# Two mixing blocks with state-space scan, attention, mLSTM and feed-forward layers

A Trainium2 kernel in Tile, and a series of changes to it. Each change is traced through the code, then its result is given.

The kernel runs 256 tokens of width 2048 through two blocks. `gemm` multiplies activations by weights as three F32R products of high and low parts, accumulated in a PSUM tile `acc`. `Stream` brings weight pieces in on the sync queue, rounds them to `whi` on the scalar engine and subtracts them to `wlo` on the vector engine, a few units ahead of the matmuls. Scan, attention and gate work runs as generators that `tick` steps between units, and `defer` places single steps at a later tick. All buffers come from tagged pools whose slots and semaphores the framework assigns from the recorded reads and writes.

## The inputs

The reference program's inputs, by name, type and shape:

~~~text
x: float32 [1, 256, 2048]
ffn1_norm: float32 [1, 2048]
ffn1_w_gate: float32 [1, 2048, 5504]
ffn1_w_up: float32 [1, 2048, 5504]
ffn1_w_down: float32 [1, 5504, 2048]
mix_norm: float32 [1, 2048]
w_in: float32 [1, 2048, 4096]
ssm_log_dt: float32 [1, 64]
ssm_a_re: float32 [1, 64, 64]
ssm_a_im: float32 [1, 64, 64]
ssm_b_re: float32 [1, 64, 64, 16]
ssm_b_im: float32 [1, 64, 64, 16]
ssm_c_re: float32 [1, 64, 16, 64]
ssm_c_im: float32 [1, 64, 16, 64]
ssm_d: float32 [1, 64, 16]
ssm_w_glu: float32 [1, 1024, 1024]
ssm_b_glu: float32 [1, 1024]
ssm_out_norm: float32 [1, 1024]
attn_out_norm: float32 [1, 1024]
w_out: float32 [1, 2048, 2048]
ffn2_norm: float32 [1, 2048]
ffn2_w_gate: float32 [1, 2048, 5504]
ffn2_w_up: float32 [1, 2048, 5504]
ffn2_w_down: float32 [1, 5504, 2048]
final_norm: float32 [2048]
c_2: float32 [1, 2048]
ctx_2: float32 [1, 256, 2048]
c_ctx_2: float32 [2048]
w_mod_2: float32 [1, 2048, 6144]
b_mod_2: float32 [1, 6144]
w_in_2: float32 [1, 2048, 17440]
b_if_2: float32 [1, 32]
conv_w_2: float32 [1, 3, 2048]
conv_b_2: float32 [1, 2048]
mh_norm_w_2: float32 [1, 2048]
q_norm_w_2: float32 [1, 128]
k_norm_w_2: float32 [1, 128]
w_branch_a_2: float32 [1, 2048, 2048]
w_branch_b_2: float32 [1, 2048, 2048]
w_out_2: float32 [1, 2048, 2048]
ln_w_2: float32 [1, 2048]
ln_b_2: float32 [1, 2048]
~~~

## The kernel

This version passes the check below. Parts that the changes do not touch are left out, as marked.

~~~python
import math
from itertools import chain
import numpy as np
from concourse import mybir
import concourse.bass as bass
import concourse.tile as tile
F32 = mybir.dt.float32
F32R = mybir.dt.float32r
I32 = mybir.dt.int32
AF = mybir.ActivationFunctionType
OP = mybir.AluOpType
AX = mybir.AxisListType
PSUM = bass.MemoryType.PSUM
DRAM = bass.MemoryType.DRAM
P = 128
D = 2048
T = 256
FF = 5504
EPS = 1e-6
class Nul:
    def __getattr__(self, name):
        return self
    def __call__(self, *a, **k):
        return self
    def __getitem__(self, i):
        return self
    def __enter__(self):
        return self
    def __exit__(self, *a):
        return False
class Parts(tuple):
    pass
class Stream:
    RAW = 3
    HI = 4
    LO = 3
    def __init__(self, K, plan):
        self.K, self.plan = K, plan
        self.off, at = {}, {}
        for key in plan or []:
            if key not in self.off:
                name, k0, nk, n0, w = key
                self.off[key] = at.get(name, 0)
                at[name] = at.get(name, 0) + P * nk * w
        self.units = []
        for p, (name, k0, nk, n0, w) in enumerate(plan or []):
            step = self.step(w)
            for u in range(0, nk, step):
                self.units.append((p, u, min(step, nk - u), w))
        self.asked, self.cur = [], 0
        self.nd = self.nh = self.ns = 0
        self.raw, self.parts = {}, {}
    @staticmethod
    def step(w):
        return 4 if w <= 256 else 2
    def ask(self, key):
        if self.plan is None:
            self.asked.append(key)
        else:
            assert self.plan[len(self.asked)] == key, (key, self.plan[len(self.asked)])
            self.asked.append(key)
    def load(self, upto):
        K = self.K
        while self.nd < min(upto, len(self.plan)):
            key = self.plan[self.nd]
            name, k0, nk, n0, w = key
            r = K.raw.tile([P, 2048], F32, tag="raw", name="raw")
            src = K.a["w_" + name]
            ap = bass.AP(tensor=src.tensor, offset=src.offset + self.off[key], ap=[[nk * w, P], [1, nk * w]])
            K.nc.sync.dma_start(r[:, :nk * w], ap)
            self.raw[self.nd] = r
            self.nd += 1
    def round(self, upto):
        K = self.K
        while self.nh < min(upto, len(self.units)):
            p, u, nu, w = self.units[self.nh]
            if u == 0:
                self.load(p + self.RAW)
                self.raw.pop(p - 2, None)
            raw = self.raw[p][:, u * w:u * w + nu * w]
            hi = K.wpool.tile([P, 1024], F32R, tag="whi", name="whi", bufs=self.HI + 1)
            K.nc.scalar.activation(hi[:, :nu * w], raw, AF.Copy)
            self.parts[self.nh] = hi, raw, nu * w
            self.nh += 1
    def split(self, upto):
        K = self.K
        while self.ns < min(upto, len(self.units)):
            hi, raw, n = self.parts[self.ns]
            lo = K.wpool.tile([P, 1024], F32R, tag="wlo", name="wlo", bufs=self.LO + 1)
            K.nc.vector.tensor_sub(lo[:, :n], raw, hi[:, :n].bitcast(F32))
            self.parts[self.ns] = hi, lo
            self.ns += 1
    def unit(self):
        if self.plan is None:
            return Nul(), Nul()
        i = self.cur
        self.cur += 1
        self.round(i + 1 + min(self.HI, i + 1))
        self.split(i + 1 + min(self.LO, i + 1))
        return self.parts.pop(i)
class Core:
    def __init__(self, nc, tc, a, plan):
        self.nc, self.tc, self.a = nc, tc, a
        self.dry = plan is None
        self.stream = Stream(self, plan)
        self.now = 0
        self.later = []
        self.side = []
        self.load = 0.0
        self.share = 1350.0
    def pools(self, ctx):
        tp = lambda **k: ctx.enter_context(self.tc.tile_pool(**k))
# ... lines 113 to 121 left out
    def b8(self, name, shape=(P, 2048), dt=F32):
        return self.big.tile(list(shape), dt, tag="b8", name=name)
    def m4(self, name, shape=(P, 1024), dt=F32):
        return self.mid.tile(list(shape), dt, tag="m4", name=name)
    def t1(self, name, shape=(P, 256), dt=F32):
        return self.sm.tile(list(shape), dt, tag="t1", name=name, bufs=6)
    def t2(self, name, shape=(P, 514), dt=F32):
        return self.sm.tile(list(shape), dt, tag="t2", name=name, bufs=3)
    def s(self, name, shape, dt=F32, bufs=4):
        return self.sm.tile(list(shape), dt, tag=name, name=name, bufs=bufs)
    def c(self, name, shape, dt=F32):
        return self.con.tile(list(shape), dt, tag=name, name=name)
    def ps(self, name="tp", shape=(P, 512)):
        return self.tps.tile(list(shape), F32, tag="tp", name=name)
    def defer(self, ticks, fn):
        self.later.append([self.now + ticks, fn])
    def spawn(self, gen, first=False):
        task = [self.now, gen, False]
        self.side.insert(0 if first else len(self.side), task)
        return task
    def step(self, task):
        try:
            r = next(task[1])
        except StopIteration:
            task[2] = True
            self.side.remove(task)
            return 0.0
        cost, lag = r if isinstance(r, tuple) else (r, 0)
        task[0] = self.now + lag
        return cost
    def tick(self):
        self.now += 1
        due = [l for l in self.later if l[0] <= self.now]
        self.later = [l for l in self.later if l[0] > self.now]
        for _, fn in due:
            fn()
        self.load = max(0.0, self.load - self.share)
        for task in list(self.side):
            while not task[2] and task[0] <= self.now and self.load < self.share:
                self.load += self.step(task)
# ... lines 162 to 166 left out
    def finish(self, *tasks):
        while not all(task[2] for task in tasks):
            self.now += 1
            for task in tasks:
                if not task[2]:
                    self.step(task)
    def gemm(self, form, name, kts, n0, w, xT, evac, early=False):
        nc = self.nc
        acc = self.accp.tile([P, 2, 512], F32, tag="acc", name="acc")
        i, nK = 0, len(kts)
        while i < nK:
            ks = kts[i:i + (2 if early and i < 4 else 4)]
            self.stream.ask((name, ks[0], len(ks), n0, w))
            step = self.stream.step(w)
            for u0 in range(0, len(ks), step):
                hi, lo = self.stream.unit()
                for j in range(min(step, len(ks) - u0)):
                    xh, xl = xT[ks[u0 + j]]
                    first, last = i == 0, i == nK - 1
                    wh, wl = hi[:, j * w:(j + 1) * w], lo[:, j * w:(j + 1) * w]
                    if form == "B":
                        for t in range(2):
                            ts = slice(t * 128, t * 128 + 128)
                            o = acc[:, t, :w]
                            nc.tensor.matmul(o, xh[:, ts], wh, start=first, stop=False)
                            nc.tensor.matmul(o, xh[:, ts], wl, start=False, stop=False)
                            nc.tensor.matmul(o, xl[:, ts], wh, start=False, stop=last)
                    else:
                        for n in range(w // 128):
                            ns = slice(n * 128, n * 128 + 128)
                            o = acc[:, n // 2, n % 2 * 256:n % 2 * 256 + 256]
                            sk = dict(skip_group_check=True)
                            nc.tensor.matmul(o, wh[:, ns], xh, start=first and n % 2 == 0, stop=False, **sk)
                            nc.tensor.matmul(o, wh[:, ns], xl, start=False, stop=False, **sk)
                            nc.tensor.matmul(o, wl[:, ns], xh, start=False, stop=last, **sk)
                    i += 1
                self.tick()
        evac(acc)
    def gemm_apart(self, name, kts, n0, w, xT, evac, mid, at):
        nc = self.nc
        acc = self.accp.tile([P, 2, 512], F32, tag="acc", name="acc")
        ops = []
        for i in range(0, len(kts), 4):
            ks = kts[i:i + 4]
            self.stream.ask((name, ks[0], len(ks), n0, w))
            for u0 in range(0, len(ks), 4):
                hi, lo = self.stream.unit()
                for j in range(4):
                    ws = slice(j * w, j * w + w)
                    xh, xl = xT[ks[u0 + j]]
                    ops += [(xh, hi[:, ws]), (xh, lo[:, ws]), (xl, hi[:, ws])]
        for t in range(2):
            for i, (x, z) in enumerate(ops):
                if t and i == at:
                    mid()
                nc.tensor.matmul(acc[:, t, :w], x[:, t * 128:t * 128 + 128], z, start=i == 0, stop=i == len(ops) - 1)
            evac(acc, t)
    def new_xT(self, n=16, name="xT"):
        out = {}
        for k0 in range(0, n, 8):
            h = self.b8(name + "h", (P, 8, 256), F32R)
            l = self.b8(name + "l", (P, 8, 256), F32R)
            for k in range(min(8, n - k0)):
                out[k0 + k] = Parts((h[:, k, :], l[:, k, :]))
                out[k0 + k].two = tuple(z[:, k:min(k + 2, 8), :] for z in (h, l))
        return out
    def to_xT(self, src, kts, xT, gain=None):
        nc = self.nc
        for i in range(0, len(kts), 2):
            pair = kts[i:i + 2]
            p = self.ps("tr")
            for j, kt in enumerate(pair):
# ... lines 239 to 250 left out
            for j, kt in enumerate(pair):
# ... lines 252 to 254 left out
                else:
                    nc.vector.scalar_tensor_tensor(lo, pj(j), gain(kt), hi.bitcast(F32), op0=OP.mult, op1=OP.subtract)
    def rsqrt(self, x, shape, name):
        v = self.nc.vector
        i = self.s(name + "i", shape, I32)
        y = self.s(name + "y", shape)
        t = self.s(name + "t", shape)
        v.tensor_scalar(i[:], x.bitcast(I32), 1, None, op0=OP.logical_shift_right)
        v.tensor_scalar(y[:].bitcast(I32), i[:], -1.0, float(0x5f3759df), op0=OP.mult, op1=OP.add)
        for _ in range(3):
            v.tensor_mul(t[:], y[:], y[:])
            v.scalar_tensor_tensor(t[:], t[:], -0.5, x, op0=OP.mult, op1=OP.mult)
            v.scalar_tensor_tensor(y[:], t[:], 1.5, y[:], op0=OP.add, op1=OP.mult)
        return y
def chunks(total, w=512):
    return [(n, min(w, total - n)) for n in range(0, total, w)]
class Norm:
    def __init__(self, K, name, n):
        self.K, self.name = K, name
        self.ss = K.s(name + "ss", (P, 2, n), bufs=1)
    def add(self, t, i, x):
        j = self.K.m4("junk", (P, 512))
        self.K.nc.scalar.activation(j[:], x, AF.Square, accum_out=self.ss[:, t, i:i + 1])
# ... lines 278 to 283 left out
    def done(self, width):
        K, m = self.K, self.mean(width)
        return K.rsqrt(m[:], (P, 2), self.name + "r")
def ffn(K, w, xT, rstd, h, finished, before_last=None):
# ... lines 288 to 292 left out
    G = {}
    def gate_up(b):
        start, width = blocks[b]
        G[b] = K.new_xT(8, "gT")
        for c0, cw in chunks(width):
# ... lines 298 to 300 left out
            def ev_gate(acc):
                for t in range(2):
                    nc.scalar.activation(sg[:, t, :cw], acc[:, t, :cw], AF.Silu, scale=rstd()[:, t:t + 1])
# ... lines 304 to 309 left out
            ks = [c0 // 128 + k for k in range(cw // 128)]
            def turn(g=g, ks=ks, c0=c0, Gb=G[b]):
                K.to_xT(lambda kt, t: g[:, t, kt * 128 - c0:kt * 128 - c0 + 128], ks, Gb)
            K.defer(2, turn)
# ... lines 314 to 316 left out
            def ev(acc):
                for t in range(2):
                    o = h[t][:, n0:n0 + nw]
                    nc.vector.scalar_tensor_tensor(o, acc[:, t, :nw], 0.5, o, op0=OP.mult, op1=OP.add)
                if b == nb - 1:
                    finished(i)
# ... lines 323 to 330 left out
MAGIC = 12582912.0
# ... lines 332 to 334 left out
TWO_PI = 6.283185307179586
# ... lines 336 to 352 left out
def ssm_prep(K):
# ... lines 354 to 400 left out
    o = K.dram.tile([2, P, 32, 32], F32, name="cfold")
# ... lines 402 to 417 left out
    K.rot = K.dram.tile([16, P, 1024], F32, name="rot")
# ... lines 419 to 438 left out
def mod_vectors(K):
# ... lines 440 to 446 left out
    K.gate = K.dram.tile([1, D], F32, name="gate")
# ... lines 448 to 458 left out
            def fetch(kt):
                if kt < 16:
                    raws[kt] = K.m4("mraw")
                    nc.sync.dma_start(raws[kt][:], a["w_mod"][kt * 128:kt * 128 + 128, n0:n0 + 1024])
# ... lines 463 to 502 left out
def ctx_norm(K):
    nc, v = K.nc, K.nc.vector
    K.cnorm = K.dram.tile([2, P, D], F32, name="cnorm")
# ... lines 506 to 522 left out
class TokenSquares:
    def __init__(self, K, name):
        self.K, self.name = K, name
        self.sum = None
    def add(self, x):
        K = self.K
# ... lines 529 to 542 left out
def ssm_states(K, uT):
    nc, v, a = K.nc, K.nc.vector, K.a
    B, C, E = {}, {}, {}
    def fetch(jp):
        if jp >= 16:
            return
        if jp % 2 == 0:
            kt = jp // 2
            B[kt] = K.t1("sB", (P, 2, 128))
            nc.gpsimd.dma_start(B[kt][:], a["s_b"][kt])
            C[kt] = K.t1("sC", (P, 2, 4, 32))
            for i in range(2):
                nc.gpsimd.dma_start(C[kt][:, i], K.cfold[i, :, 4 * kt:4 * kt + 4, :])
        E[jp] = K.m4("rot", (P, 2, 2, 256))
        nc.gpsimd.dma_start(E[jp][:].rearrange("p a b c -> p (a b c)"), K.rot[jp])
    def out(kt, ws):
        p = K.ps("sy")
        for ri in range(2):
            for j in range(4):
                q = 32 * j
                nc.tensor.matmul(p[q:q + 32, :256], C[kt][:, ri, j], ws[j // 2][:, ri, j % 2], start=ri == 0, stop=ri == 1,
                                 skip_group_check=True)
        v.scalar_tensor_tensor(uT[:, kt, :], uT[:, kt, :], K.ssd[:, kt:kt + 1], p[:, :256], op0=OP.mult, op1=OP.add)
    fetch(0)
    yield 0, 2
    ws = []
    for jp in range(16):
        kt, half = divmod(jp, 2)
        fetch(jp + 1)
        c, e = E[jp][:, 0], E[jp][:, 1]
        w, t = K.m4("ssw", (P, 2, 2, 256)), K.m4("sst", (P, 2, 2, 256))
        bs = [K.ps("bu", (P, 2, 256)) for j in range(2)]
        for ri in range(2):
            for j in range(2):
                q = 32 * (2 * half + j)
                nc.tensor.matmul(bs[j][:, ri], B[kt][q:q + 32, ri], uT[q:q + 32, kt, :], start=ri == 0, stop=True,
                                 skip_group_check=True)
        for j in range(2):
            b = bs[j]
            v.tensor_tensor(w[:, :, j], b[:], c[:, j][:, None, :].to_broadcast([P, 2, 256]), op=OP.mult)
            v.tensor_tensor(t[:, :, j], b[:], e[:, j][:, None, :].to_broadcast([P, 2, 256]), op=OP.mult)
            yield 1200
        v.tensor_sub(w[:, 0], w[:, 0], t[:, 1])
        v.tensor_add(w[:, 1], w[:, 1], t[:, 0])
        yield 1500
        for ri in range(2):
            for j in range(2):
                m = K.mag[:, 2 * jp + j:2 * jp + j + 1].to_broadcast([P, 256])
                v.tensor_tensor_scan(w[:, ri, j], m, w[:, ri, j], 0.0, op0=OP.mult, op1=OP.add)
            yield 1350
        if len(ws) == 2:
            out(kt - 1, ws)
            ws = []
        v.tensor_tensor(t[:, 0], c, w[:, 0], op=OP.mult)
        v.tensor_tensor(t[:, 1], e, w[:, 0], op=OP.mult)
        yield 1200
        v.tensor_tensor(w[:, 0], e, w[:, 1], op=OP.mult)
        v.tensor_tensor(w[:, 1], c, w[:, 1], op=OP.mult)
        yield 1200
        nc.gpsimd.tensor_add(w[:, 0], t[:, 0], w[:, 0])
        nc.gpsimd.tensor_sub(w[:, 1], w[:, 1], t[:, 1])
        del E[jp]
        ws.append(w)
        yield 100
    yield 0, 3
    out(7, ws)
    yield 300, 2
def ssm_gelu(K, uT, yT):
    nc, v = K.nc, K.nc.vector
    yT.update(K.new_xT(8, "yT"))
    for k in range(8):
        nc.scalar.activation(uT[:, k], uT[:, k], AF.Gelu_apprx_tanh)
        nc.scalar.activation(yT[k][0], uT[:, k], AF.Copy)
        v.tensor_sub(yT[k][1], uT[:, k], yT[k][0].bitcast(F32))
        if k % 2:
            yield 700
def attend1(K, qT, kT, vt, mix, sq):
    nc, v = K.nc, K.nc.vector
    COLS = (slice(0, 128), slice(128, 384))
    S, PT = {}, {}
    def scores(kt, e):
        r = slice(64 * e, 64 * e + 64)
        p = K.ps("ap")
        for t in range(2):
            nc.tensor.matmul(p[:, COLS[t]], qT[r, kt, t * 128:t * 128 + 128], kT[r, kt, :128 * (t + 1)], start=t == 0,
                             stop=True, skip_group_check=True)
        mx, den = K.s("amx", (P, 2)), K.s("aden", (P, 2))
        for t, cs in enumerate(COLS):
            v.tensor_tensor_reduce(S[kt][:, e, cs], p[:, cs], K.mask1[:, cs], 1.0, -3e38, OP.add, OP.max, mx[:, t:t + 1])
        v.tensor_scalar(mx[:], mx[:], -0.125, None, op0=OP.mult)
        for t, cs in enumerate(COLS):
            nc.scalar.activation(S[kt][:, e, cs], S[kt][:, e, cs], AF.Exp, bias=mx[:, t:t + 1], scale=0.125,
                                 accum_out=den[:, t:t + 1])
        yield 700, 1
        v.reciprocal(den[:], den[:])
        for t, cs in enumerate(COLS):
            nc.scalar.activation(S[kt][:, e, cs], S[kt][:, e, cs], AF.Copy, scale=den[:, t:t + 1])
        yield 160
    def turn(kt, e):
        if e == 0:
            PT[kt] = K.m4("aPT", (P, 2, 384))
        p = K.ps("apt")
        for i in range(3):
            o = slice(i * 128, i * 128 + 128)
            nc.tensor.transpose(p[:, o], S[kt][:, e, o], K.ident[:])
        nc.scalar.activation(PT[kt][:, e], p[:, :384], AF.Copy)
    def out(kt):
        x = PT.pop(kt)
        p = K.ps("ao")
        for s in range(2):
            for e in range(2):
                h = slice(128 * kt + 64 * e, 128 * kt + 64 * e + 64)
                o = p[64 * e:64 * e + 64]
                if s == 0:
                    nc.tensor.matmul(o[:, :256], vt[:, 0, h], x[:, e, 0:256], start=True, stop=False, skip_group_check=True)
                else:
                    nc.tensor.matmul(o[:, 128:256], vt[:, 1, h], x[:, e, 256:384], start=False, stop=True,
                                     skip_group_check=True)
        hi, lo = mix[kt]
        g = K.gain_attn[:, kt:kt + 1]
        nc.scalar.activation(hi, p[:, :256], AF.Copy, scale=g)
        v.scalar_tensor_tensor(lo, p[:, :256], g, hi.bitcast(F32), op0=OP.mult, op1=OP.subtract)
        sq.add(p[:, :256])
    for kt in range(10):
        if kt < 8:
            S[kt] = K.m4("aS", (P, 2, 384))
            yield from scores(kt, 0)
        if 0 <= kt - 2 < 8:
            out(kt - 2)
            yield 350, 0 if kt < 8 else 2
        if 0 <= kt - 1 < 8:
            turn(kt - 1, 0)
        if kt < 8:
            yield from scores(kt, 1)
        if 0 <= kt - 1 < 8:
            turn(kt - 1, 1)
            yield 0, 0 if kt < 7 else 2
def conv(K, acc, kts, y, scale):
    nc, v = K.nc, K.nc.vector
    for n, kt in enumerate(kts):
        x = acc[:, n // 2, n % 2 * 256:n % 2 * 256 + 256]
        w = lambda j: K.convw[:, j, kt:kt + 1]
        nc.scalar.activation(y[:, n], x, AF.Identity, scale=w(1), bias=w(3))
        v.scalar_tensor_tensor(y[:, n, 1:256], x[:, 0:255], w(0), y[:, n, 1:256], op0=OP.mult, op1=OP.add)
        v.scalar_tensor_tensor(y[:, n, 0:255], x[:, 1:256], w(2), y[:, n, 0:255], op0=OP.mult, op1=OP.add)
        yield 800
    nc.scalar.activation(y, y, AF.Silu)
    if scale:
        v.tensor_scalar(y, y, scale, None, op0=OP.mult)
    yield 700
DK = 128.0 ** -0.5
def ctx_columns(K, xT):
    nc, v = K.nc, K.nc.vector
    kx = list(range(16))
    K.ck = K.dram.tile([2, P, 1024], F32, name="ck")
    K.cv = K.dram.tile([2, P, 2048], F32, name="cv")
    K.cb = K.dram.tile([2, P, 1056], F32, name="cb")
# ... lines 700 to 713 left out
        def ev(acc):
            tasks.append(K.spawn(after(acc), first=True))
        K.gemm("T", "w_in_2", kx, 1024 + 512 * i, 512, xT, ev)
    def keep(dst, n0, w):
        def ev(acc):
            z = K.m4("ckeep", (P, 2, 512))
            nc.scalar.activation(z[:, :, :w], acc[:, :, :w], AF.Copy)
            for t in range(2):
                nc.gpsimd.dma_start(dst[t, :, n0:n0 + w], z[:, t, :w])
# ... lines 723 to 727 left out
    K.finish(*tasks)
def ctx_values(K, xT):
    nc = K.nc
    def ev(acc):
        z = K.m4("ckeep", (P, 2, 512))
        nc.scalar.activation(z[:], acc[:], AF.Copy)
        for t in range(2):
            nc.gpsimd.dma_start(K.cb[t, :, 544:1056], z[:, t])
    K.gemm("B", "w_in_2", list(range(16)), 4096 + 544, 512, xT, ev)
def ctx_again(K, xT):
    nc, v = K.nc, K.nc.vector
    for q in range(4):
# ... lines 740 to 749 left out
def next_norm(K, h, gain, name, xT, R, spill=None):
    N = Norm(K, name, 4)
# ... lines 752 to 779 left out
def block1(K):
    nc, v, a = K.nc, K.nc.vector, K.a
    kx = list(range(16))
    h = [K.b8(f"h{t}") for t in range(2)]
    constants(K)
    for n in range(4):
        for t in range(2):
            c = slice(n * 512, n * 512 + 512)
            nc.sync.dma_start(h[t][:, c], a["x"][t * 128:t * 128 + 128, c])
        if n < 3 and not K.dry:
            K.stream.load((2, 3, 3)[n])
    warm = K.s("warm", (P, 1), bufs=1)
    v.memset(warm[:], 0.0)
    nc.scalar.activation(warm[:], warm[:], AF.Copy)
    if not K.dry:
        K.stream.round(1)
        K.stream.split(1)
    xT = K.new_xT()
    N = Norm(K, "n1", 4)
    src = lambda kt, t: h[t][:, kt * 128:kt * 128 + 128]
    R = {}
    for n in range(4):
        turn = lambda n=n: K.to_xT(src, [4 * n + i for i in range(4)], xT, gain=K.gain(0))
        if n:
            K.defer(2 * n - 1, turn)
        else:
            turn()
        for t in range(2):
            K.defer(2 * n + 1, lambda n=n, t=t: N.add(t, n, h[t][:, n * 512:n * 512 + 512]))
    K.defer(8, lambda: R.update(n1=N.done(D)))
    K.share = 1060.0
    early = [K.spawn(chain(constants1(K), mod_vectors(K), ctx_norm(K), ssm_prep(K), mod_rows(K, (0, 1), (0, 1))))]
    K.hspill = K.dram.tile([2, P, D], F32, name="hspill")
# ... lines 813 to 821 left out
        def ev(acc):
            for q in range(2):
                o = dst[:, 4 * i + 2 * q:4 * i + 2 * q + 2, :]
                v.tensor_tensor(o, acc[:, q].rearrange("p (a b) -> p a b", a=2), R["rb"][:, None, :].to_broadcast([P, 2, 256]),
                                op=OP.mult)
# ... lines 827 to 833 left out
    K.cuT = K.dram.tile([P, 16, 256], F32, name="cuT")
# ... lines 835 to 854 left out
        def ev(acc):
            for t in range(2):
                nc.scalar.activation(vt[:, t, i * 512:i * 512 + 512], acc[:, t], AF.Copy, scale=r2[:, t:t + 1])
# ... lines 858 to 874 left out
    def add_to_h(rr, n0):
        def ev(acc):
            for t in range(2):
                o = h[t][:, n0:n0 + 512]
                v.scalar_tensor_tensor(o, acc[:, t], rr[:, t:t + 1], o, op0=OP.mult, op1=OP.add)
        return ev
    shift = {8 + k: x for k, x in mixA.items()}
    def attn_half(chunk):
        K.gemm("B", "w_out", [8 + k for k in range(8)], 512 * chunk, 512, shift, add_to_h(rA, 512 * chunk))
# ... lines 884 to 906 left out
        def ev(acc):
            tasks.append(K.spawn(glu_out(acc, i), first=True))
# ... lines 909 to 914 left out
    fin = next_norm(K, h, K.gain(2), "n3", xT3, R)
    for i, n0 in enumerate(range(0, D, 512)):
        def ev(acc):
            add_to_h(rS, n0)(acc)
            fin(i)
        K.gemm("B", "w_out", list(range(8)), n0, 512, mixS, ev)
    return h, xT3, R
def affine(K, p, kt, row, dst):
    hi, lo = dst[kt].two
    x = K.t2("aff", (P, 2, 256))
    for j in range(2):
        scale, shift = (K.modT[:, row, i, kt + j:kt + j + 1] for i in (1, 0))
        K.nc.scalar.activation(x[:, j], p[:, j * 256:j * 256 + 256], AF.Identity, scale=scale, bias=shift)
    K.nc.scalar.activation(hi, x[:], AF.Copy)
    K.nc.vector.tensor_sub(lo, x[:], hi.bitcast(F32))
    return x
NQ, NV, NIF, NOA, NZA, NQB, NZB, NGA, NGB = 0, 2048, 4096, 5152, 7200, 9248, 11296, 13344, 15392
ALPHA = 2.0 ** 0.25
def log_sigmoid(K, x, sh, out):
    v = K.nc.vector
    y, t, p = (K.s("ls" + q, sh, bufs=1) for q in "ytp")
    v.scalar_tensor_tensor(t[:], x, -1.0, x, op0=OP.mult, op1=OP.min)
    exp_exact(K, t[:], sh, "e", y[:])
    yield 3000
# ... lines 939 to 947 left out
    v.scalar_tensor_tensor(out, p[:], -2.0, t[:], op0=OP.mult, op1=OP.add)
def gate_rows(K, raw, m0):
    nc, v = K.nc, K.nc.vector
    g = K.s("gg", (P, 2, 32), bufs=1)
# ... lines 952 to 982 left out
def rows_to_cols(K, rows, name):
    nc = K.nc
    out = K.s(name, (P, 2, 2, 8), bufs=1)
    p = K.ps("rc")
    for t in range(2):
        for d in range(2):
            o = (t * 2 + d) * 8
            nc.tensor.transpose(p[:, o:o + 8], rows[:, d, t * 128:t * 128 + 128], K.ident[0:8, 0:8])
    nc.vector.tensor_copy(out[:].rearrange("p t d h -> p (t d h)"), p[:, :32])
    return out
def ctx_post(K):
# ... lines 994 to 1011 left out
    for d in range(2):
        nc.tensor.matmul(p[:, d * 8:d * 8 + 8], K.m0[:, d:d + 1].to_broadcast([8, P]), K.ident[0:8, 0:8], start=True, stop=True)
    v.tensor_copy(K.m0c[:].rearrange("p d h -> p (d h)"), p[:, :16])
    K.C0 = K.dram.tile([8, P, 2, 257], F32, name="C0")
    for h in range(8):
# ... lines 1017 to 1022 left out
        nc.gpsimd.memset(x[:, :, 256:258], 1.0)
        for t in range(2):
            nc.gpsimd.dma_start(x[:, t, 0:256], K.cv[t, :, h * 256:h * 256 + 256])
        yield 0, 2
        if h % 4 == 0:
            nc.scalar.activation(kh[:], k[:], AF.Copy)
            yield 0, 1
            v.tensor_sub(kl[:], k[:], kh[:].bitcast(F32))
            yield 1100
        for d in range(2):
            yh, yl = (K.t2(n, (P, 2, 258), F32R) for n in ("cph", "cpl"))
            for t in range(2):
                nc.scalar.activation(yh[:, t], x[:, t], AF.Copy, scale=wT[:, t, d, h:h + 1])
            yield 0, 1
            for t in range(2):
# ... lines 1038 to 1052 left out
    K.kbT = K.dram.tile([P, 4, 256], F32, name="kbT")
# ... lines 1054 to 1079 left out
def key_norm(K, x, cs, outT, n0):
# ... lines 1081 to 1100 left out
    yield 0
def query_prep(K, c, x, qT):
    nc, v = K.nc, K.nc.vector
    r = head_rms(K, x, "hr")
# ... lines 1105 to 1122 left out
def attend2(K, lane, lanes, qT, kT, va):
    nc, v = K.nc, K.nc.vector
    def parts(x, hi, lo):
        nc.scalar.activation(hi, x, AF.Copy)
        v.tensor_sub(lo, x, hi.bitcast(F32))
    for g in range(lane, 4, lanes):
        O = K.m4("o2", (P, 2, 512))
# ... lines 1130 to 1132 left out
        for hh in range(4):
# ... lines 1134 to 1150 left out
            PT = K.m4("PT2", (P, 2, 512))
# ... lines 1152 to 1170 left out
def mlstm_gates(K, raw):
    nc, v = K.nc, K.nc.vector
    yield from gate_rows(K, raw, K.m0)
    b, a, M = K.gr
    aT = rows_to_cols(K, a, "aT")
    w = K.t2("mrow", (8, 2, 256))
    v.scalar_tensor_tensor(w[:], b, -1.0, M, op0=OP.mult, op1=OP.subtract)
    nc.scalar.activation(w[:], w[:], AF.Exp)
    nM = K.m4("negM", (8, 2, 512), F32R)
    r3 = lambda i: nM[:, i].rearrange("p (d t) -> p d t", d=2)
    v.tensor_scalar(r3(0), M, -1.0, None, op0=OP.mult)
    v.scalar_tensor_tensor(r3(1), M, -1.0, r3(0).bitcast(F32), op0=OP.mult, op1=OP.subtract)
    K.pick = K.c("pick", (8, 8), F32R)
    v.tensor_copy(K.pick[:], K.ident[0:8, 0:8])
    yield 1900, 3
    emT = rows_to_cols(K, w, "emT")
    K.mg = nM, aT, emT
    yield 100
def mlstm(K, qT, kT):
    nc, v = K.nc, K.nc.vector
    nM, aT, emT = K.mg
    PARTS = ((0, 0, 256), (256, 128, 128)), ((0, 0, 128), (128, 0, 256))
    def fetch(h):
        if h >= 8:
            return None
        x = K.m4("mvc", (P, 4, 257))
        nc.gpsimd.memset(x[:, 0:2, 256:257], 1.0)
        for t in range(2):
            nc.gpsimd.dma_start(x[:, t, 0:256], K.mv[t, :, h * 256:h * 256 + 256])
        nc.gpsimd.dma_start(x[:, 2:4], K.C0[h])
        return x
    def scores(h):
        W, qi = K.m4("mW", (P, 2, 384)), K.t2("mqi", (P, 2, 256))
        m = K.ps("mM", (P, 2, 256))
        sel = K.pick[:, h:h + 1].to_broadcast([8, P])
        for i in range(2):
            nc.tensor.matmul(m[:].rearrange("p d t -> p (d t)"), sel, nM[:, i], start=i == 0, stop=i == 1)
        for d in range(2):
            for s, (o, t0, n) in enumerate(PARTS[d]):
                v.tensor_scalar(W[:, d, o:o + n], m[:, d, t0:t0 + n], aT[:, s, d, h:h + 1], 0.0, op0=OP.add, op1=OP.min)
            nc.scalar.activation(W[:, d], W[:, d], AF.Exp)
            for s, (o, t0, n) in enumerate(PARTS[d]):
                od = o + 128 * s - t0
                blk = W[:, d, od:od + 128]
                f = 1 - 2 * d
                nc.gpsimd.affine_select(out=blk, in_=blk, pattern=[[f, 128]], base=0, channel_multiplier=-f,
                                        compare_op=OP.is_ge, fill=0.0)
            nc.scalar.activation(qi[:, d], m[:, d], AF.Exp, bias=K.m0c[:, d, h:h + 1])
            v.tensor_mul(qi[:, d], qi[:, d], qT[:, h, :])
            yield 900, 1
        p = K.ps("mS", (P, 2, 256))
        for s in range(2):
            nc.tensor.matmul(p[:, s], kT[:, h, s * 128:s * 128 + 128], qT[:, h, :], start=s == 0, stop=True,
                             skip_group_check=True)
        for d in range(2):
            for s, (o, t0, n) in enumerate(PARTS[d]):
                v.tensor_tensor(W[:, d, o:o + n], W[:, d, o:o + n], p[:, s, t0:t0 + n], op=OP.mult)
        yield 1050
        hold.append((W, qi))
    def rest(h, W, qi, x):
        H = K.t2("mH", (P, 2, 256))
# ... lines 1232 to 1300 left out
def block2(K, h, R):
# ... lines 1302 to 1315 left out
    def norm(q):
        for t in range(2):
            c = slice(q * 512, q * 512 + 512)
            v.tensor_scalar(z[q][:, t], y[t][:, c], *mr[t], op0=OP.subtract, op1=OP.mult)
# ... lines 1320 to 1333 left out
    def ev_a(acc):
        v.tensor_copy(ifx[:], acc[:, :, 0:32])
        nc.scalar.activation(kraw[:, :, 0:256], acc[:, :, 32:288], AF.Copy)
    def ev_b(acc):
        nc.scalar.activation(kraw[:, :, 256:512], acc[:, :, :256], AF.Copy)
        tasks.append(K.spawn(key_norm(K, kraw, K.ropek, kT, 256)))
    def ev_c(acc):
        nc.scalar.activation(va[:, 2:4], acc[:], AF.Copy)
# ... lines 1342 to 1344 left out
        def ev(acc):
            x = K.m4("qraw", (P, 2, 512))
            nc.scalar.activation(x[:], acc[:], AF.Copy)
            tasks.append(K.spawn(query_prep(K, c, x, qT[c // 2])))
        K.gemm("B", "w_in_2", kx, NQB + 512 * c, 512, uT, ev)
    K.o2 = K.dram.tile([2, P, D], F32, name="o2")
    K.share = 1500.0
    mk, mq = K.b8("mk", (P, 8, 256)), K.b8("mq", (P, 8, 256))
    def ev_conv(dst, kt0):
        def ev(acc):
            y = dst[:, kt0 % 8:kt0 % 8 + 4, :]
            convs.append(K.spawn(conv(K, acc, [kt0 + n for n in range(4)], y, DK if dst is mk else None), first=True))
        return ev
# ... lines 1358 to 1365 left out
    K.mv = K.dram.tile([2, P, D], F32, name="mv")
    for n0 in range(0, D, 512):
        def ev(acc):
            z = K.m4("ckeep", (P, 2, 512))
            nc.scalar.activation(z[:], acc[:], AF.Copy)
            for t in range(2):
                nc.gpsimd.dma_start(K.mv[t, :, n0:n0 + 512], z[:, t])
# ... lines 1373 to 1375 left out
    K.hn = K.dram.tile([2, P, D], F32, name="hn")
# ... lines 1377 to 1389 left out
        def ev(acc):
            th = K.m4("th", (P, 2, 512))
            for t in range(2):
                nc.scalar.activation(th[:, t], acc[:, t], AF.Tanh, scale=0.5)
                v.scalar_tensor_tensor(th[:, t], th[:, t], 1.0, acc[:, t], op0=OP.add, op1=OP.mult)
            v.tensor_mul(o[:], o[:], th[:])
            K.defer(3, lambda n0=n0, o=o: turned(ybT, n0, o))
        K.gemm("B", "w_in_2", kx, NZB + n0, 512, uT, ev)
    K.mb = K.dram.tile([2, P, D], F32, name="mb")
    for n0 in range(0, D, 512):
        th = K.m4("thg", (P, 2, 512))
        def ev_g(acc):
            for t in range(2):
                nc.scalar.activation(th[:, t], acc[:, t], AF.Tanh, scale=0.5)
        def ev_w(acc):
            for t in range(2):
                v.scalar_tensor_tensor(th[:, t], th[:, t], 1.0, acc[:, t], op0=OP.add, op1=OP.mult)
                nc.gpsimd.dma_start(K.mb[t, :, n0:n0 + 512], th[:, t])
# ... lines 1408 to 1411 left out
        def ev(acc):
            for t in range(2):
                nc.scalar.activation(tg[i // 2][:, t, i % 2 * 512:i % 2 * 512 + 512], acc[:, t], AF.Tanh, scale=0.5)
# ... lines 1415 to 1443 left out
        def ev(acc):
            m = K.m4("m", (P, 2, 512))
            for t in range(2):
                v.scalar_tensor_tensor(m[:, t], tg[i // 2][:, t, i % 2 * 512:i % 2 * 512 + 512], 1.0, acc[:, t],
                                       op0=OP.add, op1=OP.mult)
            v.scalar_tensor_tensor(m[:], m[:], 0.5, mb[:], op0=OP.mult, op1=OP.add)
            K.defer(2, lambda n0=n0, m=m: turned(mT, n0, m))
        K.gemm("B", "w_branch_a_2", kx, n0, 512, yaT, ev)
    r = [K.b8("r") for _ in range(2)]
    for t in range(2):
        nc.gpsimd.dma_start(r[t][:], K.x1[t])
        K.defer(4 + 2 * t, lambda t=t: v.tensor_scalar(r[t][:], r[t][:], R["r1"][:, t:t + 1], None, op0=OP.mult))
    lnw, x5, wb = K.b8("lnw"), K.b8("x5", (5, D)), K.b8("lnwb", (5, D), F32R)
    nc.gpsimd.dma_start(lnw[:], a["ln_w"].to_broadcast([P, D]))
    nc.gpsimd.dma_start(x5[0:3, :], a["ln_w"].to_broadcast([3, D]))
    nc.gpsimd.dma_start(x5[3:5, :], a["ln_b"].to_broadcast([2, D]))
    m5 = K.s("om5", (5, 2), bufs=1)
    v.tensor_add(m5[:, 0:1], K.ident[0:5, 1:2], K.ident[0:5, 4:5])
    v.tensor_scalar(m5[:, 1:2], m5[:, 0:1], -1.0, 1.0, op0=OP.mult, op1=OP.add)
    K.defer(8, lambda: v.tensor_copy(wb[:], x5[:]))
    K.defer(10, lambda: v.tensor_sub(x5[:], x5[:], wb[:].bitcast(F32)))
    K.defer(12, lambda: v.tensor_scalar(wb[:], wb[:].bitcast(F32), m5[:, 1:2], None, op0=OP.mult))
    K.defer(13, lambda: v.scalar_tensor_tensor(wb[:], x5[:], m5[:, 0:1], wb[:].bitcast(F32), op0=OP.mult, op1=OP.add))
    st = K.t1("ost", (P, 2, 8, 6))
    co = K.s("oco", (P, 2, 5), bufs=1)
    nc.gpsimd.memset(co[:], 1.0)
    def ev_part(acc, t, n0, w):
        c = slice(n0, n0 + w)
        z = K.m4("og2", (P, 512))
        v.tensor_tensor(z[:, :w], acc[:, t, :w], gate[:, c], op=OP.mult)
        v.tensor_add(r[t][:, c], r[t][:, c], z[:, :w])
        for b in range(n0, n0 + w, 256):
            v.bn_stats(st[:, t, b // 256], r[t][:, b:b + 256])
    def weigh(t, n0, w):
        nc.gpsimd.tensor_mul(r[t][:, n0:n0 + w], r[t][:, n0:n0 + w], lnw[:, n0:n0 + w])
    for n0, w in chunks(1536) + [(1536, 256)]:
        def ev(acc):
            for t in range(2):
                ev_part(acc, t, n0, w)
            for t in range(2):
                weigh(t, n0, w)
        K.gemm("B", "w_out_2", kx, n0, w, mT, ev)
    q, L = {}, {}
    def stats(acc, t):
        ev_part(acc, t, 1792, 256)
        weigh(t, 1792, 256)
        mv = K.s("omv", (P, 2), bufs=2)
        e, y = K.s("oe", (P, 1), bufs=2), K.s("oqy", (P, 1), bufs=2)
        i, m = K.s("oqi", (P, 1), I32, bufs=2), K.s("oqt", (P, 1), bufs=2)
        v.bn_aggr(mv[:], st[:, t].rearrange("p a b -> p (a b)"))
        v.tensor_scalar(e[:], mv[:, 1:2], EPS, None, op0=OP.add)
        v.tensor_scalar(i[:], e[:].bitcast(I32), 1, None, op0=OP.logical_shift_right)
        v.tensor_scalar(y[:].bitcast(I32), i[:], -1.0, float(0x5f3759df), op0=OP.mult, op1=OP.add)
        v.tensor_scalar(e[:], e[:], -0.5, None, op0=OP.mult)
        for _ in range(3):
            v.scalar_tensor_tensor(m[:], y[:], e[:], y[:], op0=OP.mult, op1=OP.mult)
            v.scalar_tensor_tensor(y[:], m[:], 1.5, y[:], op0=OP.add, op1=OP.mult)
        q[t] = y
        v.scalar_tensor_tensor(m[:], mv[:, 0:1], -1.0, y[:], op0=OP.mult, op1=OP.mult)
        v.tensor_copy(co[:, t, 0:2].bitcast(F32R), m[:].to_broadcast([P, 2]))
        v.tensor_sub(co[:, t, 2:3], m[:], co[:, t, 0:1])
    def turn(t):
        p = K.ps("co")
        nc.tensor.transpose(p[0:5, :128], co[:, t], K.ident[:])
        L[t] = K.t1("oL", (5, 128), F32R)
        v.tensor_copy(L[t][:], p[0:5, :128])
    K.gemm_apart("w_out_2", kx, 1792, 256, mT, stats, lambda: turn(0), 42)
    zs = [K.m4("oz", (P, 512)) for _ in range(4)]
    for i, z in enumerate(zs):
        nc.scalar.activation(z[:], r[0][:, i * 512:i * 512 + 512], AF.Copy, scale=q[0][:])
    def finish_0(i):
        c = slice(i * 512, i * 512 + 512)
        p = K.ps("fo")
        nc.tensor.matmul(p[:], L[0][:], wb[:, c], start=True, stop=False)
        nc.tensor.matmul(p[:], K.ident[:], zs[i][:], start=False, stop=True)
        nc.scalar.activation(r[0][:, c], p[:], AF.Copy)
        nc.sync.dma_start(a["out"][0:128, c], r[0][:, c])
    for i in range(3):
        finish_0(i)
    turn(1)
    for n0, w in chunks(D):
        c = slice(n0, n0 + w)
        p = K.ps("fo")
        nc.tensor.matmul(p[:], L[1][:], wb[:, c], start=True, stop=True)
        v.scalar_tensor_tensor(r[1][:, c], r[1][:, c], q[1][:], p[:], op0=OP.mult, op1=OP.add)
        nc.sync.dma_start(a["out"][128:256, c], r[1][:, c])
        if n0 == 512:
            finish_0(3)
def last_norm(K, h, R):
    nc, v = K.nc, K.nc.vector
    N = Norm(K, "n4", 4)
    K.x1 = K.dram.tile([2, P, D], F32, name="x1")
    g = [K.m4("gfin") for _ in range(2)]
    for i in range(2):
        nc.gpsimd.dma_start(g[i][:], K.a["g_final"][:, i * 1024:i * 1024 + 1024].to_broadcast([P, 1024]))
    st = K.s("fst", (P, 2, 4, 6), bufs=1)
    def fin(i):
        c = slice(i * 512, i * 512 + 512)
        for t in range(2):
            N.add(t, i, h[t][:, c])
            v.tensor_mul(h[t][:, c], h[t][:, c], g[i // 2][:, i % 2 * 512:i % 2 * 512 + 512])
            v.bn_stats(st[:, t, i], h[t][:, c])
            nc.gpsimd.dma_start(K.x1[t, :, c], h[t][:, c])
        if i == 3:
            ms = N.mean(D)
            e = K.s("fe", (P, 2), bufs=1)
            mvs = K.s("fmv", (P, 2, 2), bufs=1)
            for t in range(2):
                v.bn_aggr(mvs[:, t], st[:, t].rearrange("p a b -> p (a b)"))
            v.scalar_tensor_tensor(e[:], ms[:], EPS, mvs[:, :, 1], op0=OP.mult, op1=OP.add)
            q = K.rsqrt(e[:], (P, 2), "fq")
            R["ms"], R["y"] = ms, h
            R["mr"] = [(mvs[:, t, 0:1], q[:, t:t + 1]) for t in range(2)]
    return fin
# ... lines 1558 to 1577 left out
def cols(g,n): return np.ascontiguousarray(np.asarray(g).reshape(n,128).T)
# ... lines 1579 to 1585 left out
def small(I):
# ... lines 1587 to 1601 left out
    for n,k in(("s_cre","ssm_c_re"),("s_cim","ssm_c_im")):
        z=np.zeros((2,64,32,2,16),f)
        C=I[k][0].reshape(32,2,16,64)
# ... lines 1605 to 1632 left out
_W = {
# ... lines 1634 to 1638 left out
def kernel(**inputs):
    import concourse.bacc as bacc
    from concourse.bass_utils import run_bass_kernel_spmd
    I = {k: np.asarray(v) for k, v in inputs.items()}
# ... lines 1643 to 1650 left out
    aps = {k: nc.dram_tensor(k, v.shape, mybir.dt.from_np(v.dtype), kind="ExternalInput").ap() for k, v in arrays.items()}
    aps["out"] = nc.dram_tensor("out", (T, D), F32, kind="ExternalOutput").ap()
# ... lines 1653 to 1657 left out
~~~

## The check

Each version is built for the chip and then run in the instruction-level simulator with its race detector on. The run must end, and the outputs must be finite and agree with the reference within bounds. A version can fail by a data race (a PSUM bank conflict among them), a semaphore race, a deadlock, NaN or inf, wrong values, a read of memory that it has not written, or a refusal by the build. The simulator fills memory that was never written with NaN and refuses most reads of bytes that still belong to an earlier tile. Tile gives a tile its slot at its first write; tiles of one tag take their slots in the order in which the code first writes them, while other ready work may be reordered; a deadlock over slots is found when the kernel is built.

## Change 1, to the kernel above

~~~diff
--- before.py
+++ after.py
@@ -44,9 +44,8 @@
                 at[name] = at.get(name, 0) + P * nk * w
         self.units = []
         for p, (name, k0, nk, n0, w) in enumerate(plan or []):
-            step = self.step(w)
-            for u in range(0, nk, step):
-                self.units.append((p, u, min(step, nk - u), w))
+            for u in range(0, nk, 2):
+                self.units.append((p, u, min(2, nk - u), w))
         self.asked, self.cur = [], 0
         self.nd = self.nh = self.ns = 0
         self.raw, self.parts = {}, {}
~~~

The change makes `Stream.__init__` cut every piece into units of two k-tiles whatever the width, while `step`, `gemm` and `gemm_apart` stay as they are. Two things are to be checked: whether the units listed in `units` match, in number and order, the `unit()` calls that `gemm` and `gemm_apart` make, and whether every column of `hi` and `lo` that their matmuls read has been written.

With the diff a piece of four k-tiles is two entries of `units`. `gemm` and `gemm_apart` still walk it in one step when `w <= 256` and call `unit()` once. The `(1536, 256)` gemm makes 4 calls against 8 units, so `gemm_apart`, starting at a unit c, finds at least 4 + 8 = 12 units left. Columns fall short too: at w = 256 such a unit writes 512, while `j` up to 3 reads to 1024. That fault belongs to the simulator; slots are settled earlier, in the build.

The call for c takes `whi` up to c + 4, all 5 slots, and `wlo` up to c + 3, all 4. The next three calls ask for `whi` c + 5 to c + 7 and `wlo` c + 4 to c + 6. `gemm_apart` issues no matmul until `ops` is complete, and both passes read c to c + 3. `whi` c + 4 is freed by its `tensor_sub`, the very `wlo` write that waits. The sixth `whi` and fifth `wlo` stand ahead of every matmul that returns a slot: eight tiles against 5, seven against 4.

Verdict: it deadlocks.

Result: the version deadlocked.

~~~text
DeadlockException: Deadlock detected!
Tile whi_25903 (needed by I-25904, InstActivation from kernel.py::81) is waiting for a slot of tag 'whi' (without tag= or offset=, a tile's tag is its name) of pool 'wpool' (bufs=5); all of that tag's slots are held by whi_25772, whi_25800, whi_25830, whi_25858, whi_25899.
Tile wlo_25905 (needed by I-25906, InstTensorTensor from kernel.py::89) is waiting for a slot of tag 'wlo' (without tag= or offset=, a tile's tag is its name) of pool 'wpool' (bufs=4); all of that tag's slots are held by wlo_25802, wlo_25832, wlo_25860, wlo_25901.
If the tiles on a line above must be live at the same time, raise bufs= for their tag or give some of them another tag.
  line 1652, in kernel: with tile.TileContext(nc) as tc:
~~~

## Change 2, to the kernel above

~~~diff
--- before.py
+++ after.py
@@ -1463,72 +1463,45 @@
     K.defer(8, lambda: v.tensor_copy(wb[:], x5[:]))
     K.defer(10, lambda: v.tensor_sub(x5[:], x5[:], wb[:].bitcast(F32)))
     K.defer(12, lambda: v.tensor_scalar(wb[:], wb[:].bitcast(F32), m5[:, 1:2], None, op0=OP.mult))
-    K.defer(13, lambda: v.scalar_tensor_tensor(wb[:], x5[:], m5[:, 0:1], wb[:].bitcast(F32), op0=OP.mult, op1=OP.add))
+    K.defer(14, lambda: v.scalar_tensor_tensor(wb[:], x5[:], m5[:, 0:1], wb[:].bitcast(F32), op0=OP.mult, op1=OP.add))
     st = K.t1("ost", (P, 2, 8, 6))
     co = K.s("oco", (P, 2, 5), bufs=1)
+    ch = K.s("och", (P, 2), F32R, bufs=1)
     nc.gpsimd.memset(co[:], 1.0)
-    def ev_part(acc, t, n0, w):
-        c = slice(n0, n0 + w)
-        z = K.m4("og2", (P, 512))
-        v.tensor_tensor(z[:, :w], acc[:, t, :w], gate[:, c], op=OP.mult)
-        v.tensor_add(r[t][:, c], r[t][:, c], z[:, :w])
-        for b in range(n0, n0 + w, 256):
-            v.bn_stats(st[:, t, b // 256], r[t][:, b:b + 256])
-    def weigh(t, n0, w):
-        nc.gpsimd.tensor_mul(r[t][:, n0:n0 + w], r[t][:, n0:n0 + w], lnw[:, n0:n0 + w])
-    for n0, w in chunks(1536) + [(1536, 256)]:
+    for n0, w in chunks(1536) + [(1536, 256), (1792, 256)]:
         def ev(acc):
-            for t in range(2):
-                ev_part(acc, t, n0, w)
-            for t in range(2):
-                weigh(t, n0, w)
+            c = slice(n0, n0 + w)
+            for t in range(2):
+                z = K.m4("og2", (P, 512))
+                v.tensor_tensor(z[:, :w], acc[:, t, :w], gate[:, c], op=OP.mult)
+                v.tensor_add(r[t][:, c], r[t][:, c], z[:, :w])
+                for b in range(n0, n0 + w, 256):
+                    v.bn_stats(st[:, t, b // 256], r[t][:, b:b + 256])
+            for t in range(2):
+                nc.gpsimd.tensor_mul(r[t][:, c], r[t][:, c], lnw[:, c])
         K.gemm("B", "w_out_2", kx, n0, w, mT, ev)
-    q, L = {}, {}
-    def stats(acc, t):
-        ev_part(acc, t, 1792, 256)
-        weigh(t, 1792, 256)
-        mv = K.s("omv", (P, 2), bufs=2)
-        e, y = K.s("oe", (P, 1), bufs=2), K.s("oqy", (P, 1), bufs=2)
-        i, m = K.s("oqi", (P, 1), I32, bufs=2), K.s("oqt", (P, 1), bufs=2)
-        v.bn_aggr(mv[:], st[:, t].rearrange("p a b -> p (a b)"))
-        v.tensor_scalar(e[:], mv[:, 1:2], EPS, None, op0=OP.add)
-        v.tensor_scalar(i[:], e[:].bitcast(I32), 1, None, op0=OP.logical_shift_right)
-        v.tensor_scalar(y[:].bitcast(I32), i[:], -1.0, float(0x5f3759df), op0=OP.mult, op1=OP.add)
-        v.tensor_scalar(e[:], e[:], -0.5, None, op0=OP.mult)
-        for _ in range(3):
-            v.scalar_tensor_tensor(m[:], y[:], e[:], y[:], op0=OP.mult, op1=OP.mult)
-            v.scalar_tensor_tensor(y[:], m[:], 1.5, y[:], op0=OP.add, op1=OP.mult)
-        q[t] = y
-        v.scalar_tensor_tensor(m[:], mv[:, 0:1], -1.0, y[:], op0=OP.mult, op1=OP.mult)
-        v.tensor_copy(co[:, t, 0:2].bitcast(F32R), m[:].to_broadcast([P, 2]))
-        v.tensor_sub(co[:, t, 2:3], m[:], co[:, t, 0:1])
-    def turn(t):
-        p = K.ps("co")
-        nc.tensor.transpose(p[0:5, :128], co[:, t], K.ident[:])
-        L[t] = K.t1("oL", (5, 128), F32R)
-        v.tensor_copy(L[t][:], p[0:5, :128])
-    K.gemm_apart("w_out_2", kx, 1792, 256, mT, stats, lambda: turn(0), 42)
-    zs = [K.m4("oz", (P, 512)) for _ in range(4)]
-    for i, z in enumerate(zs):
-        nc.scalar.activation(z[:], r[0][:, i * 512:i * 512 + 512], AF.Copy, scale=q[0][:])
-    def finish_0(i):
-        c = slice(i * 512, i * 512 + 512)
-        p = K.ps("fo")
-        nc.tensor.matmul(p[:], L[0][:], wb[:, c], start=True, stop=False)
-        nc.tensor.matmul(p[:], K.ident[:], zs[i][:], start=False, stop=True)
-        nc.scalar.activation(r[0][:, c], p[:], AF.Copy)
-        nc.sync.dma_start(a["out"][0:128, c], r[0][:, c])
-    for i in range(3):
-        finish_0(i)
-    turn(1)
+    mv = K.s("omv", (P, 2, 2), bufs=1)
+    e = K.s("oe", (P, 2), bufs=1)
+    for t in range(2):
+        v.bn_aggr(mv[:, t], st[:, t].rearrange("p a b -> p (a b)"))
+    v.tensor_scalar(e[:], mv[:, :, 1], EPS, None, op0=OP.add)
+    q = K.rsqrt(e[:], (P, 2), "oq")
+    v.scalar_tensor_tensor(e[:], mv[:, :, 0], -1.0, q[:], op0=OP.mult, op1=OP.mult)
+    v.tensor_copy(ch[:], e[:])
+    v.tensor_copy(co[:, :, 0:2], ch[:, :, None].bitcast(F32).to_broadcast([P, 2, 2]))
+    v.tensor_sub(co[:, :, 2], e[:], ch[:].bitcast(F32))
+    p = K.ps("co")
+    for t in range(2):
+        nc.tensor.transpose(p[0:5, t * 128:t * 128 + 128], co[:, t], K.ident[:])
+    L = K.t1("oL", (5, 256), F32R)
+    v.tensor_copy(L[:], p[0:5, :256])
     for n0, w in chunks(D):
         c = slice(n0, n0 + w)
-        p = K.ps("fo")
-        nc.tensor.matmul(p[:], L[1][:], wb[:, c], start=True, stop=True)
-        v.scalar_tensor_tensor(r[1][:, c], r[1][:, c], q[1][:], p[:], op0=OP.mult, op1=OP.add)
-        nc.sync.dma_start(a["out"][128:256, c], r[1][:, c])
-        if n0 == 512:
-            finish_0(3)
+        for t in range(2):
+            p = K.ps("fo")
+            nc.tensor.matmul(p[:], L[:, t * 128:t * 128 + 128], wb[:, c], start=True, stop=True)
+            v.scalar_tensor_tensor(r[t][:, c], r[t][:, c], q[:, t:t + 1], p[:], op0=OP.mult, op1=OP.add)
+            nc.sync.dma_start(a["out"][t * 128:t * 128 + 128, c], r[t][:, c])
 def last_norm(K, h, R):
     nc, v = K.nc, K.nc.vector
     N = Norm(K, "n4", 4)
~~~

The change replaces the per-half ending built on `gemm_apart` with an ordinary `gemm` and one shared computation of `q`, `co` and `L` for both token halves. Two things are to be checked: whether the five columns of `co`, rounded through `ch` and turned into `L`, match the five rows of `wb`, and whether every deferred write of `wb` is issued before the `fo` matmuls.

`e` holds minus the mean times `q`, and `ch` holds it rounded to F32R. `co` is set to 1.0; columns 0 and 1 take `ch`, column 2 takes `e` minus `ch`, columns 3 and 4 stay 1. The two transposes fill columns 0-127 and 128-255 of `p`, so `L[:, t * 128:t * 128 + 128]` belongs to half t. `m5[:, 0:1]` is 1 at rows 1 and 4, which makes the rows of `wb` rounded weight, weight remainder, rounded weight, rounded bias, bias remainder. The five products add to `e` times weight plus bias, less one product of two remainders.

The deferred steps on `wb` and `x5` fall at ticks 8, 10, 12 and 14. `gemm` ticks once per unit: 8 for each of three chunks of 512 and 4 for each of two of 256, together 32. The last write of `wb` is issued in the second gemm, and the framework orders the later `fo` matmuls behind it as reads after a write. The 1792 gemm makes the four `unit()` calls that `gemm_apart` made, so the stream stays in step.

Verdict: it passes the check.

Result: the version passed the check.

## Change 3, on top of change 2

~~~diff
--- before.py
+++ after.py
@@ -44,15 +44,11 @@
                 at[name] = at.get(name, 0) + P * nk * w
         self.units = []
         for p, (name, k0, nk, n0, w) in enumerate(plan or []):
-            step = self.step(w)
-            for u in range(0, nk, step):
-                self.units.append((p, u, min(step, nk - u), w))
+            for u in range(0, nk, 2):
+                self.units.append((p, u, min(2, nk - u), w))
         self.asked, self.cur = [], 0
         self.nd = self.nh = self.ns = 0
         self.raw, self.parts = {}, {}
-    @staticmethod
-    def step(w):
-        return 4 if w <= 256 else 2
     def ask(self, key):
         if self.plan is None:
             self.asked.append(key)
@@ -177,10 +173,9 @@
         while i < nK:
             ks = kts[i:i + (2 if early and i < 4 else 4)]
             self.stream.ask((name, ks[0], len(ks), n0, w))
-            step = self.stream.step(w)
-            for u0 in range(0, len(ks), step):
+            for u0 in range(0, len(ks), 2):
                 hi, lo = self.stream.unit()
-                for j in range(min(step, len(ks) - u0)):
+                for j in range(min(2, len(ks) - u0)):
                     xh, xl = xT[ks[u0 + j]]
                     first, last = i == 0, i == nK - 1
                     wh, wl = hi[:, j * w:(j + 1) * w], lo[:, j * w:(j + 1) * w]
@@ -202,25 +197,6 @@
                     i += 1
                 self.tick()
         evac(acc)
-    def gemm_apart(self, name, kts, n0, w, xT, evac, mid, at):
-        nc = self.nc
-        acc = self.accp.tile([P, 2, 512], F32, tag="acc", name="acc")
-        ops = []
-        for i in range(0, len(kts), 4):
-            ks = kts[i:i + 4]
-            self.stream.ask((name, ks[0], len(ks), n0, w))
-            for u0 in range(0, len(ks), 4):
-                hi, lo = self.stream.unit()
-                for j in range(4):
-                    ws = slice(j * w, j * w + w)
-                    xh, xl = xT[ks[u0 + j]]
-                    ops += [(xh, hi[:, ws]), (xh, lo[:, ws]), (xl, hi[:, ws])]
-        for t in range(2):
-            for i, (x, z) in enumerate(ops):
-                if t and i == at:
-                    mid()
-                nc.tensor.matmul(acc[:, t, :w], x[:, t * 128:t * 128 + 128], z, start=i == 0, stop=i == len(ops) - 1)
-            evac(acc, t)
     def new_xT(self, n=16, name="xT"):
         out = {}
         for k0 in range(0, n, 8):
@@ -638,14 +614,15 @@
         for t, cs in enumerate(COLS):
             nc.scalar.activation(S[kt][:, e, cs], S[kt][:, e, cs], AF.Copy, scale=den[:, t:t + 1])
         yield 160
-    def turn(kt, e):
-        if e == 0:
-            PT[kt] = K.m4("aPT", (P, 2, 384))
-        p = K.ps("apt")
-        for i in range(3):
-            o = slice(i * 128, i * 128 + 128)
-            nc.tensor.transpose(p[:, o], S[kt][:, e, o], K.ident[:])
-        nc.scalar.activation(PT[kt][:, e], p[:, :384], AF.Copy)
+    def turn(kt):
+        s = S.pop(kt)
+        PT[kt] = K.m4("aPT", (P, 2, 384))
+        for e in range(2):
+            p = K.ps("apt")
+            for i in range(3):
+                o = slice(i * 128, i * 128 + 128)
+                nc.tensor.transpose(p[:, o], s[:, e, o], K.ident[:])
+            nc.scalar.activation(PT[kt][:, e], p[:, :384], AF.Copy)
     def out(kt):
         x = PT.pop(kt)
         p = K.ps("ao")
@@ -670,12 +647,10 @@
         if 0 <= kt - 2 < 8:
             out(kt - 2)
             yield 350, 0 if kt < 8 else 2
-        if 0 <= kt - 1 < 8:
-            turn(kt - 1, 0)
         if kt < 8:
             yield from scores(kt, 1)
         if 0 <= kt - 1 < 8:
-            turn(kt - 1, 1)
+            turn(kt - 1)
             yield 0, 0 if kt < 7 else 2
 def conv(K, acc, kts, y, scale):
     nc, v = K.nc, K.nc.vector
@@ -788,12 +763,6 @@
             nc.sync.dma_start(h[t][:, c], a["x"][t * 128:t * 128 + 128, c])
         if n < 3 and not K.dry:
             K.stream.load((2, 3, 3)[n])
-    warm = K.s("warm", (P, 1), bufs=1)
-    v.memset(warm[:], 0.0)
-    nc.scalar.activation(warm[:], warm[:], AF.Copy)
-    if not K.dry:
-        K.stream.round(1)
-        K.stream.split(1)
     xT = K.new_xT()
     N = Norm(K, "n1", 4)
     src = lambda kt, t: h[t][:, kt * 128:kt * 128 + 128]
~~~

The change fixes units at two k-tiles in `Stream` and `gemm`, removes `gemm_apart` and the warm-up block, and makes `turn` handle both halves of a head pair in one call. Two things are to be checked: whether `units` and the `unit()` calls in `gemm` agree for every width, and whether `S` and `PT` tiles are written, read and released in an order that their `m4` slots allow.

`units` steps through `range(0, nk, 2)` and `gemm` through `range(0, len(ks), 2)`, where `ask` records `len(ks)` as nk. A piece of four k-tiles gives two entries and two calls, a piece of two gives one of each. Both sides take `min(2, ...)` of the rest, so `j` reads exactly the nu * w columns written, and 2 * 512 = 1024 fills the tile. Matmuls of unit i are issued before call i + 1, which asks for `whi` i + 5 and `wlo` i + 4 out of 5 and 4 slots. Without the warm-up the first `unit()` does `round(2)` and `split(2)` itself.

`S[kt]` is first written in `scores(kt, 0)` and completed in `scores(kt, 1)`; `turn(kt)` reads it one trip later, and `out(kt)` reads `PT[kt]` the trip after that. At the first write of `S[kt]`, `S[kt - 1]` and `PT[kt - 2]` are live; at that of `PT[kt - 1]`, both `S` tiles are, `out(kt - 2)` being past. That is three `m4` tiles, as in the version it starts from, and every tile a write waits for has its reads issued earlier.

Verdict: it passes the check.

Result: the version passed the check.
